# FFN prologue reworked: both halves' inverse-RMS factors computed together in one small PSUM bank, with matching changes to bank marking, weight-refill timing and the pacing of the background modulation work

A Trainium2 kernel in Tile, reviewed for correctness before it was run.

## The reference

~~~python
import math
import jax, jax.numpy as jnp
from jax import lax
import numpy as np
D_MODEL = 1024
BATCH = 1
SEQ = 512
DEPTH = 2
GRID_W = 64
CTX_LEN = 256
D_MIX = D_MODEL
CONV_W = D_MIX // 4
CONV_GROUPS = 4
CONV_K = 31
GLA_W = D_MIX // 4
GLA_HEADS = 4
GLA_DV = GLA_W // GLA_HEADS
GLA_DK = GLA_DV // 2
GLA_RANK = 16
GLA_GATE_NORM = 16.0
GLA_CHUNK = 64
ATT_W = D_MIX - CONV_W - GLA_W
HEAD_DIM = 64
N_HEADS = ATT_W // HEAD_DIM
N_KV_HEADS = 2
Q_BLOCK = 128
ROPE_BASE = 10000.0
ROT_FREQS = HEAD_DIM // 4
D_FF = 2816
N_MOD = 9
EPS = 1e-6
IN_SIZES = (CONV_W, CONV_W, GLA_HEADS * GLA_DK, GLA_HEADS * GLA_DK, GLA_W, GLA_W,
            GLA_RANK, GLA_RANK, ATT_W, N_KV_HEADS * HEAD_DIM, N_KV_HEADS * HEAD_DIM)
IN_WIDTH = sum(IN_SIZES)
kernel_name = "hymba_style_conv_gla_gqa_macaron_dit"
def rms_norm(x, g):
    xf = x.astype(jnp.float32)
    y = xf * lax.rsqrt(jnp.mean(xf * xf, axis=-1, keepdims=True) + EPS)
    return (y * g.astype(jnp.float32)).astype(x.dtype)
def pre(x, mod, j, g):
    return rms_norm(x, g) * (1 + mod[:, :, 3 * j + 1]) + mod[:, :, 3 * j]
def half_ffn(x, mod, j, g, w1, w2):
    gu = pre(x, mod, j, g) @ w1
    a, u = jnp.split(gu, 2, axis=-1)
    return x + 0.5 * mod[:, :, 3 * j + 2] * ((jax.nn.silu(a) * u) @ w2)
def split_proj(p):
    idx = np.cumsum(np.array(IN_SIZES))[:-1].tolist()
    return jnp.split(p, idx, axis=-1)
def conv_module(a, gate, w_dw, b_dw, g, b):
    h = a * jax.nn.sigmoid(gate)
    h = lax.conv_general_dilated(h, w_dw[:, None, :].astype(h.dtype), window_strides=(1,),
                                 padding=[(CONV_K // 2, CONV_K // 2)],
                                 dimension_numbers=('NWC', 'WIO', 'NWC'),
                                 feature_group_count=CONV_W) + b_dw
    B, T, C = h.shape
    hf = h.astype(jnp.float32).reshape(B, T, CONV_GROUPS, C // CONV_GROUPS)
    mu = jnp.mean(hf, axis=-1, keepdims=True)
    var = jnp.mean(jnp.square(hf - mu), axis=-1, keepdims=True)
    hf = ((hf - mu) * lax.rsqrt(var + EPS)).reshape(B, T, C) * g + b
    return jax.nn.silu(hf).astype(a.dtype)
def gla_inputs(p, w_gate, b_gate):
    B, T, _ = p[2].shape
    f = lambda t, d: t.astype(jnp.float32).reshape(B, T, GLA_HEADS, d)
    q = f(p[2], GLA_DK) * (GLA_DK ** -0.5)
    k = f(p[3], GLA_DK)
    v = f(p[4], GLA_DV)
    la_f = f(jax.nn.log_sigmoid(p[6].astype(jnp.float32) @ w_gate[0].astype(jnp.float32)
                                 + b_gate[0].astype(jnp.float32)) / GLA_GATE_NORM, GLA_DK)
    la_b = f(jax.nn.log_sigmoid(p[7].astype(jnp.float32) @ w_gate[1].astype(jnp.float32)
                                 + b_gate[1].astype(jnp.float32)) / GLA_GATE_NORM, GLA_DK)
    return q, k, v, la_f, la_b
def gla_chunked(q, k, v, log_a, s0):
    B, T, H, DK = q.shape
    DV = v.shape[-1]
    C = GLA_CHUNK
    N = T // C
    q = q.reshape(B, N, C, H, DK)
    k = k.reshape(B, N, C, H, DK)
    v = v.reshape(B, N, C, H, DV)
    bcum = jnp.cumsum(log_a.reshape(B, N, C, H, DK), axis=2)
    b_last = bcum[:, :, -1]
    q_e = q * jnp.exp(bcum)
    k_e = k * jnp.exp(-bcum)
    k_end = k * jnp.exp(b_last[:, :, None] - bcum)
    mask = jnp.tril(jnp.ones((C, C), dtype=bool))
    att = jnp.where(mask, jnp.einsum('bnihd,bnjhd->bnhij', q_e, k_e), 0.0)
    o = jnp.einsum('bnhij,bnjhv->bnihv', att, v)
    ds = jnp.einsum('bnjhd,bnjhv->bnhdv', k_end, v)
    decay = jnp.exp(b_last)
    def step(s, inp):
        dec, d = inp
        return dec[..., None] * s + d, s
    s_fin, s_start = lax.scan(step, s0, (jnp.moveaxis(decay, 1, 0), jnp.moveaxis(ds, 1, 0)))
    s_start = jnp.moveaxis(s_start, 0, 1)
    o = o + jnp.einsum('bnihd,bnhdv->bnihv', q_e, s_start)
    return o.reshape(B, T, H, DV), s_fin
def gla_bidir(q, k, v, la_f, la_b, s0_f, s0_b):
    flip = lambda t: jnp.flip(t, axis=1)
    o_f, s_f = gla_chunked(q, k, v, la_f, s0_f)
    o_b, s_b = gla_chunked(flip(q), flip(k), flip(v), flip(la_b), s0_b)
    return o_f + flip(o_b), s_f, s_b
def gla_output(o, r, g):
    B, T = r.shape[:2]
    on = rms_norm(o, g).reshape(B, T, GLA_W)
    return (on * jax.nn.silu(r.astype(jnp.float32))).astype(r.dtype)
def rope2d(x, cos, sin):
    B, T, H, HD = x.shape
    xr = x.reshape(B, T, H, 2, 2, HD // 4)
    x1, x2 = xr[..., 0, :], xr[..., 1, :]
    c, s = cos[:, None], sin[:, None]
    out = jnp.stack([x1 * c - x2 * s, x2 * c + x1 * s], axis=-2)
    return out.reshape(B, T, H, HD).astype(x.dtype)
def group_q(q):
    B, T, H, HD = q.shape
    return (q * (HD ** -0.5)).reshape(B, T, N_KV_HEADS, H // N_KV_HEADS, HD)
def attend(qi, k, v):
    s = jnp.einsum('bqkgd,bskd->bkgqs', qi, k).astype(jnp.float32)
    p = jax.nn.softmax(s, axis=-1).astype(v.dtype)
    return jnp.einsum('bkgqs,bskd->bqkgd', p, v)
def attention_latent(q, k_all, v_all):
    B, S = q.shape[:2]
    nb = S // Q_BLOCK
    qg = group_q(q)
    qb = jnp.moveaxis(qg.reshape(B, nb, Q_BLOCK, *qg.shape[2:]), 1, 0)
    o = lax.map(lambda qi: attend(qi, k_all, v_all), qb)
    return jnp.moveaxis(o, 0, 1).reshape(B, S, ATT_W)
def token_mix(hx, hc, cos, sin, w_in, w_out, w_dw, b_dw, cn_g, cn_b, w_gate, b_gate,
              gla_g, qn_g, kn_g, last):
    B, S, _ = hx.shape
    L = hc.shape[1]
    px = split_proj(hx @ w_in)
    pc = split_proj(hc @ w_in)
    conv_x = conv_module(px[0], px[1], w_dw, b_dw, cn_g, cn_b)
    qx, kx, vx, lfx, lbx = gla_inputs(px, w_gate, b_gate)
    qc, kc, vc, lfc, lbc = gla_inputs(pc, w_gate, b_gate)
    zeros = jnp.zeros((B, GLA_HEADS, GLA_DK, GLA_DV), jnp.float32)
    o_c, s_f, s_b = gla_bidir(qc, kc, vc, lfc, lbc, zeros, zeros)
    o_x, _, _ = gla_bidir(qx, kx, vx, lfx, lbx, s_f, s_b)
    gla_x = gla_output(o_x, px[5], gla_g)
    aqx = rope2d(rms_norm(px[8].reshape(B, S, N_HEADS, HEAD_DIM), qn_g), cos, sin)
    akx = rope2d(rms_norm(px[9].reshape(B, S, N_KV_HEADS, HEAD_DIM), kn_g), cos, sin)
    avx = px[10].reshape(B, S, N_KV_HEADS, HEAD_DIM)
    akc = rms_norm(pc[9].reshape(B, L, N_KV_HEADS, HEAD_DIM), kn_g)
    avc = pc[10].reshape(B, L, N_KV_HEADS, HEAD_DIM)
    k_all = jnp.concatenate([akc, akx], axis=1)
    v_all = jnp.concatenate([avc, avx], axis=1)
    att_x = attention_latent(aqx, k_all, v_all)
    y_x = jnp.concatenate([conv_x, gla_x, att_x], axis=-1) @ w_out
    if last:
        return y_x, None
    conv_c = conv_module(pc[0], pc[1], w_dw, b_dw, cn_g, cn_b)
    gla_c = gla_output(o_c, pc[5], gla_g)
    aqc = rms_norm(pc[8].reshape(B, L, N_HEADS, HEAD_DIM), qn_g)
    att_c = attend(group_q(aqc), akc, avc).reshape(B, L, ATT_W)
    y_c = jnp.concatenate([conv_c, gla_c, att_c], axis=-1) @ w_out
    return y_x, y_c
def layer(x, ctx, mod_x, mod_c, cos, sin, g_norm, w_ffn_in, w_ffn_out, w_in, w_out, w_dw, b_dw,
          cn_g, cn_b, w_gate, b_gate, gla_g, qn_g, kn_g, last):
    x = half_ffn(x, mod_x, 0, g_norm[0], w_ffn_in[0], w_ffn_out[0])
    ctx = half_ffn(ctx, mod_c, 0, g_norm[0], w_ffn_in[0], w_ffn_out[0])
    hx = pre(x, mod_x, 1, g_norm[1])
    hc = pre(ctx, mod_c, 1, g_norm[1])
    y_x, y_c = token_mix(hx, hc, cos, sin, w_in, w_out, w_dw, b_dw, cn_g, cn_b, w_gate, b_gate,
                         gla_g, qn_g, kn_g, last)
    x = x + mod_x[:, :, 5] * y_x
    x = half_ffn(x, mod_x, 2, g_norm[2], w_ffn_in[1], w_ffn_out[1])
    if not last:
        ctx = ctx + mod_c[:, :, 5] * y_c
        ctx = half_ffn(ctx, mod_c, 2, g_norm[2], w_ffn_in[1], w_ffn_out[1])
    return x, ctx
def setup_inputs(seed: int = 0) -> dict:
    key = jax.random.key(seed)
    ks = jax.random.split(key, 20)
    nrm = lambda k, shape, s: jax.random.normal(k, shape, jnp.float32) * s
    D = D_MODEL
    return {
        "x": nrm(ks[0], (BATCH, SEQ, D), 1.0),
        "c": nrm(ks[1], (BATCH, D), 1.0),
        "ctx": nrm(ks[2], (BATCH, CTX_LEN, D), 1.0),
        "c_ctx": nrm(ks[3], (D,), 1.0),
        "w_ada": nrm(ks[4], (DEPTH, D, N_MOD * D), 0.5 * D ** -0.5),
        "b_ada": nrm(ks[5], (DEPTH, N_MOD * D), 0.02),
        "g_norm": 1.0 + nrm(ks[6], (DEPTH, 3, D), 0.02),
        "w_ffn_in": nrm(ks[7], (DEPTH, 2, D, 2 * D_FF), D ** -0.5),
        "w_ffn_out": nrm(ks[8], (DEPTH, 2, D_FF, D), D_FF ** -0.5),
        "w_in": nrm(ks[9], (DEPTH, D, IN_WIDTH), D ** -0.5),
        "w_out": nrm(ks[10], (DEPTH, D_MIX, D), D_MIX ** -0.5),
        "w_dw": nrm(ks[11], (DEPTH, CONV_K, CONV_W), CONV_K ** -0.5),
        "b_dw": nrm(ks[12], (DEPTH, CONV_W), 0.02),
        "conv_norm_g": 1.0 + nrm(ks[13], (DEPTH, CONV_W), 0.02),
        "conv_norm_b": nrm(ks[14], (DEPTH, CONV_W), 0.02),
        "w_gla_gate": nrm(ks[15], (DEPTH, 2, GLA_RANK, GLA_HEADS * GLA_DK), GLA_RANK ** -0.5),
        "b_gla_gate": nrm(ks[16], (DEPTH, 2, GLA_HEADS * GLA_DK), 0.1),
        "gla_norm_g": 1.0 + nrm(ks[17], (DEPTH, GLA_HEADS, GLA_DV), 0.02),
        "q_norm_g": 1.0 + nrm(ks[18], (DEPTH, HEAD_DIM), 0.02),
        "k_norm_g": 1.0 + nrm(ks[19], (DEPTH, HEAD_DIM), 0.02),
    }
def reference(x, c, ctx, c_ctx, w_ada, b_ada, g_norm, w_ffn_in, w_ffn_out, w_in, w_out, w_dw, b_dw,
              conv_norm_g, conv_norm_b, w_gla_gate, b_gla_gate, gla_norm_g, q_norm_g, k_norm_g):
    B, S, D = x.shape
    rows_n = S // GRID_W
    row = jnp.repeat(jnp.arange(rows_n), GRID_W).astype(jnp.float32)
    col = jnp.tile(jnp.arange(GRID_W), rows_n).astype(jnp.float32)
    freqs = ROPE_BASE ** (-jnp.arange(ROT_FREQS, dtype=jnp.float32) / ROT_FREQS)
    ang = jnp.stack([row[:, None] * freqs, col[:, None] * freqs], axis=1)
    cos, sin = jnp.cos(ang), jnp.sin(ang)
    sc = jax.nn.silu(c)
    scc = jax.nn.silu(c_ctx)
    for i in range(DEPTH):
        last = i == DEPTH - 1
        mod_x = (sc @ w_ada[i] + b_ada[i]).reshape(B, 1, N_MOD, D)
        mod_c = (scc @ w_ada[i] + b_ada[i]).reshape(1, 1, N_MOD, D)
        x, ctx = layer(x, ctx, mod_x, mod_c, cos, sin, g_norm[i], w_ffn_in[i], w_ffn_out[i],
                       w_in[i], w_out[i], w_dw[i], b_dw[i], conv_norm_g[i], conv_norm_b[i],
                       w_gla_gate[i], b_gla_gate[i], gla_norm_g[i], q_norm_g[i], k_norm_g[i], last)
    return x
_drawn_inputs = setup_inputs
def setup_inputs(seed=0):
    import zlib
    import numpy as np
    out = dict(_drawn_inputs(seed))
    spreads = {}
    factors = {'ctx': 2.811,
     'g_norm': 6.318,
     'b_dw': 43.465,
     'conv_norm_g': 64.0,
     'conv_norm_b': 64.0,
     'b_gla_gate': 8.0,
     'gla_norm_g': 8.0,
     'q_norm_g': 8.0,
     'k_norm_g': 8.0}
    for name, (base, spread) in spreads.items():
        noise = np.random.default_rng([zlib.crc32(name.encode()), seed]).standard_normal(out[name].shape)
        drawn = base * np.exp(spread * noise) if base else spread * noise
        out[name] = __import__('jax').numpy.asarray(drawn.astype(out[name].dtype))
    for name, factor in factors.items():
        out[name] = (out[name] * factor).astype(out[name].dtype)
    return out
~~~

## The kernel before

This version passed the check below.

Parts that the change does not touch are left out, as marked.

~~~python
import collections
import itertools
from contextlib import ExitStack
import concourse.bass as bass
import concourse.tile as tile
from concourse import mybir
from concourse._compat import with_exitstack
F32 = mybir.dt.float32
F32R = mybir.dt.float32r
I32 = mybir.dt.int32
AF = mybir.ActivationFunctionType
ALU = mybir.AluOpType
AX = mybir.AxisListType
PSUM = bass.MemoryType.PSUM
P = 128
D = 1024
KT = D // P
NX = 512
NCT = 256
T = NX + NCT
DEPTH = 2
FT = 22
N_MOD = 9
CONV_K = 31
EPS = 1e-6
TOKW = 416
O_BADA = 0
O_GN = 72
O_WDW = O_GN + 24
O_BDW = O_WDW + 62
O_CNG = O_BDW + 2
O_CNB = O_CNG + 2
O_GLG = O_CNB + 2
O_QN = O_GLG + 2
O_KN = O_QN + 1
CSTS = O_KN + 1
O_WG = CSTS
CSTW = O_WG + 256
G_ID = 0
G_CEN = 128
G_HM = 256
G_SEL = 260
G_UM = 262
G_ONE = 390
G_SEV = 391
GLBS = 394
G_UF = 394
G_UB = G_UF + 128
G_SF = G_UF + 256
G_SB = G_UF + 384
G_COS = G_UF + 512
G_SIN = G_COS + 512
GLBW = G_SIN + 512
SEGX = (0, NX)
SEGC = (NX, NCT)
SLOTS = {"a": 4, "b": 4, "c": 2, "d": 6, "A": 8, "E": 5, "F": 4, "v": 1, "q": 2, "m": 4}
HOLD = 2
ORDER = ['k001k1coos2oo2r', 'k101ock0o2323soro']
PD = [0, 1, 0, 1, 2, 2, 2, 2]
GN = [13, 16, 18, 19, 22, 24]
PC = [0, 1, 0, 1, 1, 1, 1, 0]
TAPS = 16
TP = 0
CP = 6
NS = [1, 4, 5]
APS = 0
FS = [2, 2]
FP = 1
FN = 2
FSTEP = 1
AM = 0
LA = 2
HEADS = 4
RAW = 4
RING = 5
DRAW = 2
DRING = 3
@with_exitstack
def backbone_kernel(ctx: ExitStack, tc: tile.TileContext, xT_d, cT_d, wada_d, w1_d, w2_d, wt_d, wk_d, wo_d,
                    cst_d, glb_d, out_d):
    nc = tc.nc
    const = ctx.enter_context(tc.tile_pool(name="const", bufs=1))
    wp = ctx.enter_context(tc.tile_pool(name="wp", bufs=1))
    sp = ctx.enter_context(tc.tile_pool(name="sp", bufs=1))
    sm = ctx.enter_context(tc.tile_pool(name="sm", bufs=4))
    big = ctx.enter_context(tc.tile_pool(name="big", bufs=2, space=PSUM))
    sml = ctx.enter_context(tc.tile_pool(name="sml", bufs=2, space=PSUM))
    park = ctx.enter_context(tc.tile_pool(name="park", bufs=1, space=bass.MemoryType.DRAM))
    glb = const.tile([P, GLBS], F32, name="glb")
    cst = [const.tile([P, CSTS], F32, name=f"cst{l}") for l in range(DEPTH)]
    mods = [const.tile([P, 2, N_MOD * KT], F32, name=f"mods{l}") for l in range(DEPTH)]
    gs = [const.tile([P, 2, 3 * KT], F32, name=f"gs{l}") for l in range(DEPTH)]
    spad = const.tile([P, 2 * KT + 30], F32, name="spad")
# ... lines 94 to 101 left out
    def slot(tag, name, shape=(P, T), dt=F32):
        return sp.tile(list(shape), dt, tag=tag, name=name, bufs=SLOTS[tag[0]])
# ... lines 104 to 107 left out
    def bigt(name):
        return big.tile([P, 1024], F32, tag="big", name=name)
    def smlt(name, shape=(P, 512), tag="sml"):
        return sml.tile(list(shape), F32, tag=tag, name=name, bufs=2 if tag == "sml" else 1)
    def load(src, n=1024):
        r = wp.tile([P, 1024], F32, tag="raw", name="raw", bufs=RAW)
        nc.sync.dma_start(out=r[:, :n], in_=src)
        return r
    def load_half(src):
        r = wp.tile([P, 512], F32, tag="rawd", name="rawd", bufs=DRAW)
        nc.sync.dma_start(out=r[:, :src.shape[1]], in_=src)
        return r
    def unit(src, tag="w"):
        n = src.shape[1]
        w = wp.tile([P, 2, 512], F32R, tag=tag, name=tag, bufs=RING if tag == "w" else DRING)
        split(w[:, 0, :n], w[:, 1, :n], src)
        return w[:, 0], w[:, 1]
    def load_split(src, n=512):
        r = load(src, 2 * n)
        u = [unit(r[:, i * n:(i + 1) * n], ("w", "wd")[i]) for i in range(2)]
        return lambda k: tuple(v[:, k % 4 * P:(k % 4 + 1) * P] for v in u[k // 4])
    def split(hi, lo, src):
        nc.scalar.copy(out=hi, in_=src)
        nc.vector.tensor_tensor(out=lo, in0=src, in1=hi.bitcast(F32), op=ALU.subtract)
    def rsqrt(v, n):
        y = sm.tile([P, 12], F32, tag="rsq_y", name="rsq_y")[:, :n]
        nv = sm.tile([P, 12], F32, tag="rsq_n", name="rsq_n")[:, :n]
        a = sm.tile([P, 12], F32, tag="rsq_a", name="rsq_a")[:, :n]
# ... lines 136 to 144 left out
        return y
    def ada_out(l, m, ks, nv, src):
        n = len(ks)
        c = m * KT + ks[0]
# ... lines 149 to 157 left out
    def ada(l, todo):
        work = [(m, half, b) for m in todo for half in range(2) for b in range(2)]
        def fetch(m, half, b):
            rs = [slot("m", "adaw", (P, 512)) for _ in range(4)]
            for k, r in enumerate(rs):
# ... lines 163 to 166 left out
        for i, (m, half, b) in enumerate(work):
# ... lines 168 to 175 left out
            if b == 1:
# ... lines 177 to 180 left out
                yield
                ps = smlt("adapt", tag="ao")
                for s in range(4):
                    nc.tensor.matmul(out=ps[:, 2 * s:2 * s + 2], lhsT=a[:, s * P:(s + 1) * P], rhs=sev,
                                     start=True, stop=True, skip_group_check=True)
                ada_out(l, m, range(4 * half, 4 * half + 4), nv, lambda v: ps[:, v:8:2])
            yield
    def ada_first(l):
# ... lines 189 to 195 left out
        tags = iter(["a2"] * 4 + ["b2"] * 4 + ["d2"] * 6 + ["a1"] * 4 + ["b1"] * 4 + ["d1"] * 6 + ["E"] * 4)
        for half in range(2):
            for m in (1, 0):
                tag = "pj" if m > half else "ao"
                ps = smlt("adaps", tag=tag)
                for b in range(2):
                    rs = [slot(next(tags), "adaw", (P, 512)) for _ in range(4)]
                    for k, r in enumerate(rs):
                        nc.sync.dma_start(out=r, in_=wada_d[l, m, 4 * b + k, :, half * 512:(half + 1) * 512])
                    for k, r in enumerate(rs):
                        nc.tensor.matmul(out=ps[32 * k:32 * k + 32, :], lhsT=spad[:, 2 * (4 * b + k):][:, :32], rhs=r,
                                         start=b == 0, stop=b == 1, skip_group_check=True, tile_position=(0, 32 * k))
                a = slot("q", "adasb", (P, 512))
                nc.scalar.copy(out=a, in_=ps)
                ps = smlt("adapt", tag=tag)
                for s in range(4):
                    nc.tensor.matmul(out=ps[:, 2 * s:2 * s + 2], lhsT=a[:, s * P:(s + 1) * P], rhs=sev,
                                     start=True, stop=True, skip_group_check=True)
                ada_out(l, m, range(4 * half, 4 * half + 4), 2, lambda v: ps[:, v:8:2])
            yield
    def chain(*gens):
        for g in gens:
            yield from g
    def advance(gen, n=1):
        for _ in range(n):
            if next(gen, StopIteration) is StopIteration:
                return
    xt = [None] * KT
    class Stats:
        def __init__(self):
            self.acc = {}
            self.last = {}
            self.n = collections.Counter()
        def square(self, seg, k):
            t0, n = seg
            self.n[t0] += 1
            if self.n[t0] == 1:
                self.acc[t0] = slot("m", "acc", (P, 512))
                nc.scalar.activation(out=self.acc[t0][:, :n], in_=xt[k][:, t0:t0 + n], func=AF.Square)
                return False
            s = slot("m", "sq", (P, 512))
            nc.scalar.activation(out=s[:, :n], in_=xt[k][:, t0:t0 + n], func=AF.Square)
            if self.n[t0] < KT:
                nc.gpsimd.tensor_tensor(out=self.acc[t0][:, :n], in0=self.acc[t0][:, :n], in1=s[:, :n], op=ALU.add)
                return False
            self.last[t0] = s
            return True
        def spread(self, seg, st=None):
            t0, n = seg
            nt = n // P
            srcs = [self.acc[t0][:, :n], self.last[t0][:, :n]]
            if st is None:
                st = bigt("st")
                self.rb = rb = st[:, 512:1024]
            else:
                self.rb, st = st[:, :n], st[:, n:]
                rb = self.rb
            for i, src in enumerate(srcs):
                for t in range(nt):
                    nc.tensor.matmul(out=st[:, t:t + 1], lhsT=src[:, t * P:(t + 1) * P], rhs=ones,
                                     start=(i == 0 and t == 0), stop=(i == len(srcs) - 1 and t == nt - 1), skip_group_check=True)
            var = sm.tile([P, 4], F32, tag="var", name="var")
            nc.vector.tensor_scalar(out=var[:, :nt], in0=st[:, :nt], scalar1=1.0 / D, scalar2=EPS,
                                    op0=ALU.mult, op1=ALU.add)
            r = rsqrt(var[:, :nt], nt)
            yield
            for t in range(nt):
                nc.tensor.transpose(out=rb[:, t * P:(t + 1) * P], in_=r[:, t:t + 1].to_broadcast([P, P]),
                                    identity=ident)
            yield
    class Norm(Stats):
        def __init__(self, l, j, g):
# ... lines 268 to 270 left out
            self.pending = iter(())
        def feed(self, seg, k, j):
            done = self.square(seg, k)
            if seg == SEGX:
                advance(self.pending, PD[j])
            if done:
                advance(self.pending, KT)
                self.pending = self.finish(seg)
                if seg == SEGX:
                    advance(self.pending, KT + 2)
        def finish(self, seg):
            l, j = self.l, self.j
            t0, n = seg
            v = 0 if t0 < NX else 1
            if self.hh is None:
                self.hh, self.hl = htiles(self.g, "n")
            yield from self.spread(seg)
            rb = self.rb
            for k in range(KT):
                a = slot("F", "nrm")
                hi, lo = self.hh[k][:, t0:t0 + n], self.hl[k][:, t0:t0 + n]
                shift = mods[l][:, v, 3 * j * KT + k:3 * j * KT + k + 1]
                nc.vector.scalar_tensor_tensor(out=a[:, :n], in0=xt[k][:, t0:t0 + n],
                                               scalar=gs[l][:, v, j * KT + k:j * KT + k + 1], in1=rb[:, :n],
                                               op0=ALU.mult, op1=ALU.mult)
                nc.scalar.activation(out=hi, in_=a[:, :n], func=AF.Identity, bias=shift)
                nc.vector.scalar_tensor_tensor(out=lo, in0=a[:, :n], scalar=shift, in1=hi.bitcast(F32), op0=ALU.add,
                                               op1=ALU.subtract)
                yield
    class Combos(Stats):
        TAGS = {"b": ["a2"] * 4 + ["b2"] * 4, "13": ["d2"] * 4 + ["c1"] * 2 + ["d1"] * 2, "24": ["a1"] * 4 + ["b1"] * 4,
                "22": ["d1"] * 4}
        def __init__(self, l, j, nh, room, apart=False):
            super().__init__()
            self.apart = apart
            self.l, self.j, self.nh, self.w = l, j, nh, nh + 2
            self.r = slot("v", "rinv", (P, 2, self.w))
            nc.gpsimd.memset(self.r[:, :, nh:], 1.0)
            self.factor = [self.factors(0)]
            self.x = {n: [None] * 4 for n in ("11", "21", "22", "T1", "T2", "T3", "T4")}
            self.b, self.room = {}, ("F", room)
            self.have = collections.Counter()
            self.steps = 0
            self.todo = []
        def half(self, h):
            return (h * self.nh, self.nh)
        def parts(self, h):
            a, b = h * self.nh, (h + 1) * self.nh
            return [(t, n, v) for t, n, v in ((a, min(b, NX) - a, 0), (max(a, NX), b - max(a, NX), 1)) if n > 0]
        def feed(self, h, k, j):
            if self.square(self.half(h), k) and h == 0:
                self.later(2, lambda: advance(self.factor[0]))
                self.later(5, lambda: advance(self.factor[0], 2))
            l, nh = self.l, self.nh
            i, p = divmod(k, 4)
            if (h, p) not in self.b:
                self.b[h, p] = slot(self.room[h], f"h{h}", (P, 2, self.w))
            a = self.b[h, p]
            for t, n, v in self.parts(h):
                o = t - h * nh
                nc.scalar.activation(out=a[:, i, o:o + n], in_=xt[k][:, t:t + n], func=AF.Copy,
                                     scale=gs[l][:, v, self.j * KT + k:self.j * KT + k + 1])
            c = 3 * self.j * KT + k
            nc.scalar.copy(out=a[:, i, nh:], in_=mods[l][:, v, c:c + 1].to_broadcast([P, 2]))
            self.have[h, p] += 1
            if self.apart and h == 0:
                if i == 0:
                    self.x["11"][p], self.x["21"][p] = zip(*[[v[:, e] for e in range(2)] for v in (
                        slot(t, "xb" + c, (P, 2, self.w), F32R) for t, c in zip(self.TAGS["b"][2 * p:], "hl"))])
                split(*self.x[("11", "21")[i]][p], a[:, i])
            elif self.have[h, p] == 2:
                self.combine(h, p)
            self.step()
        def later(self, n, act):
            self.todo.append((self.steps + n, act))
        def step(self):
            self.steps += 1
            due = [t for t in self.todo if t[0] < self.steps]
            self.todo = [t for t in self.todo if t[0] >= self.steps]
            for _, act in sorted(due, key=lambda t: t[0]):
                act()
        def factors(self, h, st=None):
            yield from self.spread(self.half(h), st)
            nc.scalar.copy(out=self.r[:, h, :self.nh], in_=self.rb[:, :self.nh])
            yield
        def pair(self, lag, name, src, tags, names, p):
            shape = (P, len(names), self.w)
            made = []
            def high():
                made.extend(slot(t, name + "hl"[i], shape, F32R) for i, t in enumerate(tags))
                nc.scalar.copy(out=made[0], in_=src)
                for e, n in enumerate(names):
                    self.x[n][p] = made[0][:, e], made[1][:, e]
            def low():
                nc.vector.tensor_tensor(out=made[1], in0=src, in1=made[0].bitcast(F32), op=ALU.subtract)
            self.later(lag, high)
            self.later(lag + 1, low)
        def combine(self, h, p):
            a = self.b[h, p]
# ... lines 370 to 375 left out
            def sums():
                t.append(slot("E", "t13", (P, 2, self.w)))
                nc.vector.tensor_tensor(out=t[0][:, 0], in0=a[:, 0], in1=b[:, 0], op=ALU.subtract)
                nc.gpsimd.tensor_tensor(out=b[:, 0], in0=a[:, 1], in1=t[0][:, 0], op=ALU.subtract)
                nc.vector.tensor_tensor(out=t[0][:, 1], in0=a[:, 1], in1=a[:, 0], op=ALU.subtract)
                nc.gpsimd.tensor_tensor(out=b[:, 1], in0=b[:, 1], in1=b[:, 0], op=ALU.subtract)
                self.pair(1, "xt", t[0], tags["13"], ("T1", "T3"), p)
            self.later(1, sums)
            self.single(2, a, p)
            self.pair(3, "xt", b, tags["24"], ("T2", "T4"), p)
        def single(self, lag, a, p):
            made = []
            def high():
                made.append(slot(self.TAGS["22"][p], "x22", (P, 2, self.w), F32R))
                nc.scalar.copy(out=made[0][:, 0], in_=a[:, 1])
                self.x["22"][p] = made[0][:, 0], made[0][:, 1]
            def low():
                nc.vector.tensor_tensor(out=made[0][:, 1], in0=a[:, 1], in1=made[0][:, 0].bitcast(F32),
                                        op=ALU.subtract)
            self.later(lag, high)
            self.later(lag + 1, low)
    def mm3(outs, w, m, segs, first, last):
        for o, (t0, n) in zip(outs, segs):
            nc.tensor.matmul(out=o, lhsT=w[0], rhs=m[0][:, t0:t0 + n], start=first, stop=False)
        for o, (t0, n) in zip(outs, segs):
            nc.tensor.matmul(out=o, lhsT=w[0], rhs=m[1][:, t0:t0 + n], start=False, stop=False)
        for o, (t0, n) in zip(outs, segs):
            nc.tensor.matmul(out=o, lhsT=w[1], rhs=m[0][:, t0:t0 + n], start=False, stop=last)
    def add_gated(l, mod, d, seg, o):
        t0, n = seg
        for a, b, v in ((t0, min(t0 + n, NX), 0), (max(t0, NX), t0 + n, 1)):
            if b > a:
                x = xt[d][:, a:b]
                nc.vector.scalar_tensor_tensor(out=x, in0=o[:, a - t0:b - t0],
                                               scalar=mods[l][:, v, mod * KT + d:mod * KT + d + 1],
                                               in1=x, op0=ALU.mult, op1=ALU.add)
    def plan():
        last = FT // 2 - 1
        seq = [("h1", f) for f in range(HEADS)] + [("h2", f) for f in range(HEADS)]
        downs = collections.deque(("d", c, d) for c in range(last - 1) for d in range(KT))
        late = []
        def add(f, r):
            seq.append(("p", f, r))
            seq.extend(late)
# ... lines 420 to 438 left out
    PLAN = plan()
    class Feed:
        def __init__(self, l, i):
# ... lines 442 to 447 left out
            self.dearly = True
        def fill(self, n):
            if self.early:
                self.early = False
# ... lines 452 to 483 left out
        def ups(self, l, i):
# ... lines 485 to 493 left out
            def sums(f):
# ... lines 495 to 497 left out
                s1[f] = slot("q", "s1", (P, 512))
                pool(s1[f], ru[:, lo], ru[:, hi], ALU.add)
                pool(ru[:, lo], ra[:, lo], ru[:, lo])
                if f < HEADS:
                    pool(ra[:, lo], s1[f], ra[:, lo])
                    pool(ra[:, hi], ra[:, hi], ra[:, lo])
            def one(f, r):
                ra, ru = raws["u", f]
                if r == 0:
                    u = unit(ra[:, lo])
                    pool(ra[:, lo], s1[f], ra[:, lo])
                elif r == 1:
                    u = unit(ra[:, hi])
                    pool(ra[:, hi], ra[:, hi], ra[:, lo])
                else:
                    u = unit({2: s1[f], 3: ra[:, lo], 4: ru[:, lo], 5: ra[:, hi], 6: ru[:, hi]}[r])
                return u
            stage(HEADS - 1)
            yield
            for item in PLAN:
                if item[0] == "h1":
                    yield unit(raws["h", item[1]][0][:, lo])
                elif item[0] == "h2":
                    u = unit(raws["h", item[1]][0][:, hi])
                    if item[1] == 0:
                        stage(HEADS)
                    yield u
                    if item[1] == 1:
                        stage(HEADS + 1)
                    elif item[1] == 3:
                        sums(0)
                        sums(1)
                elif item[0] == "p":
                    f, r = item[1:]
                    if f > 1 and r == (2 if f < HEADS else 0):
                        stage(HEADS + f + (f < FT - 1))
                    sums(f)
                    yield one(f, r)
                    if r == 4 and f % 2 == 1 and f + 2 == FT - 1:
                        stage(HEADS + f + 1)
                        sums(f + 1)
                    elif r == 4 and f > 1 and f + 1 < FT:
                        sums(f + 1)
            rs = []
            for n, (f, c) in enumerate([(FT - 1, lo)] + [(f, hi) for f in range(FT - 4, FT)]):
                rs.append(load(w2_d[l, i, f, :, c], 512))
                if n:
                    yield unit(rs.pop(0)[:, :512])
            yield unit(rs.pop(0)[:, :512])
    ends_of = {}
    def ffn(l, i, cb, segs, fill, after, feed, nxt, between=None):
        j = 2 * i
        nh, wd = cb.nh, cb.w
        x = cb.x
        rf = [cb.r[:, h] for h in range(2)]
        n1 = [(a - nh, n, v) for a, n, v in cb.parts(1)]
        ends = ends_of[l, i]
        held = [0]
        def release(n):
            feed.fill(held[0])
            held[0] = n
        def prod(o, b, start, post=None):
            (hi, lo), = feed.get(1)
            for p in range(4):
                ws = slice(p * P, (p + 1) * P)
                for e, (w, m) in enumerate(((hi, b[p][0]), (hi, b[p][1]), (lo, b[p][0]))):
                    nc.tensor.matmul(out=o, lhsT=w[:, ws], rhs=m, start=start and p == 0 and e == 0,
                                     stop=p == 3 and e == 2, skip_group_check=True)
            if post is not None:
                post()
            release(1)
        add = lambda out, a, b: nc.vector.tensor_tensor(out=out, in0=a, in1=b, op=ALU.add)
        mul = lambda out, a, b: nc.vector.tensor_tensor(out=out, in0=a, in1=b, op=ALU.mult)
        silu = lambda a, bias: nc.scalar.activation(out=a, in_=a, func=AF.Silu, bias=bias)
        gate = lambda u, bias, v: nc.vector.scalar_tensor_tensor(out=u, in0=u, scalar=bias, in1=v, op0=ALU.add,
                                                                 op1=ALU.mult)
        steps = 2 + 6 * fill[1]
        early = 7 if (l, i) == (0, 0) else 0
        ticks = [0, 0]
        def tick():
            ticks[0] += 1
            n, first = ticks[0], 2 * HEADS + 8
            if n <= first:
                n = max(early * n // first, ticks[1])
            else:
                n = min(steps, early + (steps - early) * (n - first) // 190)
            advance(fill[0], n - ticks[1])
            ticks[1] = n
        class Up:
            def __init__(self, f, e, banks):
                self.f, self.banks = f, banks
                self.y = slot("F", "upy", (P, 2, wd))
                self.z = slot("F", "upz", (P, 2, wd))
                self.own = e is None
                self.v0 = self.y[:, 0] if e is None else e[:, 1]
                if e is not None:
                    nc.scalar.copy(out=banks[0], in_=e[:, 0])
            def product(self, r):
                a, b, c, d = self.banks
                y, z, v0 = self.y, self.z, self.v0
                o, name = ((a, "11"), (b, "21"), (d, "T1"), (a, "T2"), (a, "T3"), (c, "22"), (a, "T4"))[r]
                prod(o, x[name], r in (0, 2))
                if r == 0:
                    nc.scalar.copy(out=b, in_=a)
                elif r == 1:
                    mul(v0, b, rf[0])
                elif r == 2:
                    nc.scalar.copy(out=z[:, 1], in_=d)
                    if b is not None and self.own:
                        silu(v0[:, :nh], v0[:, nh:nh + 1])
                elif r == 3:
                    add(c, a, z[:, 1])
                elif r == 4:
                    add(z[:, 1], a, z[:, 1])
                    mul(z[:, 1], z[:, 1], rf[1])
                elif r == 5:
                    mul(y[:, 1], c, rf[1])
                else:
                    for t, n, v in n1:
                        silu(y[:, 1, t:t + n], (y[:, 1] if v else v0)[:, nh:nh + 1])
                    mul(z[:, 0], a, rf[0])
                    gate(z[:, 0, :nh], z[:, 0, nh:nh + 1], v0[:, :nh])
                    for t, n, v in n1:
                        gate(z[:, 1, t:t + n], z[:, v, nh:nh + 1], y[:, 1, t:t + n])
            def pair(self):
                t = ("E", "c2", "E", "d2")[self.f % 4]
                gh = slot(t, "gh", (P, 2, nh), F32R)
                gl = slot(t, "gl", (P, 2, nh), F32R)
                split(gh, gl, self.z[:, :, :nh])
                return tuple(v.rearrange("p a n -> p (a n)") for v in (gh, gl))
        def down_part(o, w, g, d, seg, qs):
# ... lines 629 to 631 left out
        def down_seg(w, g, d, seg, tag):
            o = smlt("dn", tag=tag)
            down_part(o, w, g, d, seg, range(len(w)))
            add_gated(l, 3 * j + 2, d, seg, o)
        flip = itertools.cycle(["sml", "pj", "sml"])
        w = [None]
        def down(g, d):
            if d % 4 == 0:
                w[0] = feed.dget(2)
            for seg in segs:
                down_seg(w[0], g, d, seg, next(flip))
            if d % 4 == 3:
                feed.dfill(2)
        def tail(g):
            release(0)
            w = [feed.dget(3) + feed.get(1), feed.get(4)]
            for e, seg in enumerate(ends):
                for n, d in enumerate(range(KT) if e == 0 else (4, 5, 0, 6, 1, 7, 2, 3)):
                    if e == 0 and d == 0:
                        o = [smlt("dn", tag=t) for t in ("sml", "pj")]
                        for v in range(2):
                            down_part(o[v], w[0], g, v, seg, (0, 1))
                    if e == 0 and d < 2:
                        down_part(o[d], w[0], g, d, seg, (2, 3))
                        add_gated(l, 3 * j + 2, d, seg, o[d])
                    else:
                        down_seg(w[d // 4], g, d, seg, ("sml", "pj", "sml", "ao")[d % 4])
                    if nxt is not None and e == 1 and n == 2:
                        nxt.dfill(0)
                        nxt.fill(0)
                    if nxt is not None and e == 1 and n in (5, 6):
                        nxt.fill(2 if n == 5 else RING - 2)
                    after(seg, d, n)
        with tc.manual_schedule():
            head = {}
            t0 = bigt("up")
            for f in range(HEADS):
                o = t0[:, :wd] if f == 3 else smlt("up", tag=("sml", "sml", "pj")[f])[:, :wd]
                e = slot(("c2", "c2", "d2", "d2")[f], "head", (P, 2, wd))
                head[f] = e, o
                prod(o, x["11"], True)
                nc.scalar.copy(out=e[:, 0], in_=o)
                if between is not None:
                    continue
                if f == 2:
                    advance(cb.factor[0], 3)
                elif f == 3:
                    t1 = bigt("up")
                    cb.factor.append(cb.factors(1, t1[:, :512]))
                    advance(cb.factor[1])
                cb.step()
                tick()
            if between is not None:
                between()
                advance(fill[0])
                ticks[1] = 1
                advance(cb.factor[0], 3)
                t1 = bigt("up")
                cb.factor.append(cb.factors(1, t1[:, :512]))
                advance(cb.factor[1])
            for f in range(HEADS):
                e, o = head[f]
                prod(o, x["21"], False, lambda: nc.scalar.copy(out=e[:, 1], in_=o))
                cb.step()
                tick()
            while cb.todo:
                cb.step()
            main = [t[:, c:c + wd] for t in (t0, t1) for c in (0, 512)]
            def mark(banks):
                for o in banks:
                    nc.tensor.matmul(out=o, lhsT=x["11"][0][0][:, :P], rhs=x["11"][0][0], start=True, stop=True,
                                     skip_group_check=True)
            mark([main[n] for n in (0, 1, 3)])
            g, ups = {}, {}
            turn = itertools.cycle([(0, 2, 3, 1), (2, 0, 1, 3)])
            value = [head[f][0][:, 1] for f in range(HEADS)]
            def begin(f):
                if f in (1, FT - 1):
                    banks = [smlt("upb", tag=t)[:, :wd] for t in ("sml", "sml", "pj", "ao")[:3 + (f > 1)]]
                    mark(banks)
                    banks[1:1] = [None] * (f == 1)
                else:
                    banks = [main[n] for n in next(turn)]
                if f == FT - 2:
                    advance(fill[0], 1000)
                ups[f] = Up(f, head.pop(f)[0] if f in head else None, banks)
            for item in PLAN[2 * HEADS:]:
                kind, f, *r = item
                if kind == "p":
                    if r[0] == 6 and f in (1, 2):
                        begin(f + 1)
                    if f not in ups:
                        begin(f)
                    ups[f].product(r[0])
                    if 2 * r[0] - 4 + f < HEADS and f < 2:
                        e = value[2 * r[0] - 4 + f]
                        mul(e, e, rf[0])
                        silu(e[:, :nh], e[:, nh:nh + 1])
                    if item == ("p", 1, 2):
                        advance(cb.factor[1], 2)
                        mark(main[2:3])
                    if item in (("p", 0, 3), ("p", 0, 4), ("p", 1, 6)):
                        feed.dfill(DRING // 3)
                    if f < FT - 2:
                        tick()
                elif kind == "g":
                    g[f] = ups.pop(f).pair()
                else:
                    down((g[2 * f], g[2 * f + 1]), r[0])
                    tick()
            tail([g[f] for f in range(FT - 4, FT)])
    PJ = ("pj", "ao")
    SWAP = [(i + 16) % 32 for i in range(32)]
    def col(l, o):
        return cst[l][:, o:o + 1]
    def mix(l, nm, last, gr, new_norm, ends, feed):
        hh, hl = nm.hh, nm.hl
        o_ = "2"
        gB, gC, gG, gD = "d" + o_, "a" + o_, "b" + o_, "c" + o_
        own = [SEGX] if last else [SEGX, SEGC]
        both = [SEGX, SEGC]
        no = sum(n for _, n in own)
        nto = no // P
        def proj(m, segs, evac, step=KT, tag=None):
            w = load_split(wt_d[l, m])
            for seg in segs:
                p = smlt("pj", tag=tag) if tag else pjt("pj")
                for k in range(KT):
                    mm3([p[:, :seg[1]]], w(k), (hh[k], hl[k]), [seg], k == 0, k == KT - 1)
                    if (k + 1) % step == 0 and k < KT - 1:
                        yield
                evac(p[:, :seg[1]], slice(seg[0], seg[0] + seg[1]))
                yield
        def pair(a, b, *more):
            todo = (a, b) + more
            gens = [proj(m, [SEGC, SEGX] if segs == both else segs, ev, 1) for m, segs, ev in todo]
            for g, (_, segs, _) in zip(gens, todo):
                if segs == both:
                    advance(g, KT)
            for _ in range(KT):
                advance(gens[0])
                advance(gens[1])
            for g in gens[2:]:
                advance(g, KT)
        flip = itertools.count()
        solo = []
        def pjt(name):
            return smlt(name, tag=PJ[1 if solo else next(flip) % 2])
        def run(gen):
            for _ in gen:
                pass
        def stats(src, nt, st):
            st = st[:, :16].rearrange("p (t h) -> p t h", h=2)
            for t in range(nt):
                nc.tensor.matmul(out=st[:, t, :], lhsT=src[:, t * P:(t + 1) * P], rhs=sel2, start=True, stop=True)
            return st
        def inv_rms(st, nt):
            var = sm.tile([P, 12], F32, tag="var12", name="var12")
            nc.vector.tensor_scalar(out=var[:, :2 * nt], in0=st[:, :nt, :].rearrange("p t h -> p (t h)"),
                                    scalar1=1.0 / 64, scalar2=EPS, op0=ALU.mult, op1=ALU.add)
            return rsqrt(var[:, :2 * nt], 2 * nt)
        def spread(r, nt):
            rb = bigt("spread")
            w = slot("F", "rexp", (P, 12, 64))
            nc.scalar.copy(out=w[:, :2 * nt, :], in_=r.unsqueeze(2).to_broadcast([P, 2 * nt, 64]))
# ... lines 797 to 800 left out
        pk = park.tile([P, KT, T], F32, name=f"park{l}", tag=f"park{l}")
        for k in range(KT):
            nc.sync.dma_start(out=pk[:, k, :no], in_=xt[k][:, :no])
        csn = wp.tile([P, 1024], F32, tag="raw", name="csn", bufs=RAW)
# ... lines 805 to 856 left out
        for t in range(6):
# ... lines 858 to 860 left out
            gk = sm.tile([P, 32], F32, tag="gk", name="gk")
# ... lines 862 to 900 left out
        for d in range(2):
# ... lines 902 to 906 left out
            dc = sm.tile([P, 12], F32, tag=f"dec{d}", name=f"dec{d}", bufs=1)
# ... lines 908 to 1002 left out
        def rope(x, sh):
# ... lines 1004 to 1006 left out
            nc.vector.tensor_tensor(out=x[:, :NX], in0=x[:, :NX], in1=sh[:, :NX], op=ALU.add)
        def copy_rows(dst, d0, src, s0, n):
            nc.sync.dma_start(out=dst[d0:d0 + 64, :n].bitcast(F32), in_=src[s0:s0 + 64, :n].bitcast(F32))
        K2, Q2, NRQ = [], {}, {}
# ... lines 1011 to 1031 left out
        def queries(m, step=KT):
# ... lines 1033 to 1045 left out
            NRQ[m] = sm.tile([P, 12], F32, tag=f"rq{m}", name=f"rq{m}", bufs=1)
# ... lines 1047 to 1118 left out
        def scores(m, t, e):
            ks, k0, nk = keys(t)
            if (t, e) == (0, 0):
                sums[m] = sm.tile([P, 12], F32, tag="sums", name="sums", bufs=2)
# ... lines 1123 to 1131 left out
            mn = sm.tile([P, 1], F32, tag="mn", name="mn")
# ... lines 1133 to 1299 left out
def _layout(inputs):
# ... lines 1301 to 1326 left out
    for l in range(DEPTH):
# ... lines 1328 to 1333 left out
        c[:, O_QN] = np.tile(g["q_norm_g"][l], 2)
        c[:, O_KN] = np.tile(g["k_norm_g"][l], 2)
# ... lines 1336 to 1367 left out
def kernel(**inputs):
# ... lines 1369 to 1373 left out
    for name, a in _layout(inputs).items():
        arrays[f"in_{name}_dram"] = a
        args.append(nc.dram_tensor(f"in_{name}_dram", a.shape, mybir.dt.from_np(a.dtype), kind="ExternalInput").ap())
    args.append(nc.dram_tensor("out_0_dram", (P, KT, NX), F32, kind="ExternalOutput").ap())
# ... lines 1378 to 1383 left out
~~~

## The change

The change replaces the two per-half factor generators, which borrowed banks of the large PSUM pool, with one generator. It sums the squares of both halves into spare columns of the "ao" bank, runs a single `rsqrt` over all token tiles, and broadcasts each half back through the same bank. That leaves both "up" tiles free from the start, so all four main banks can be marked together after the head. The background modulation steps are moved behind the factor work, and two weight refills in the first products are postponed to even out the load on the engines.

~~~diff
--- before.py
+++ after.py
@@ -239,18 +239,14 @@
                 nc.gpsimd.tensor_tensor(out=self.acc[t0][:, :n], in0=self.acc[t0][:, :n], in1=s[:, :n], op=ALU.add)
                 return False
             self.last[t0] = s
             return True
-        def spread(self, seg, st=None):
+        def spread(self, seg):
             t0, n = seg
             nt = n // P
             srcs = [self.acc[t0][:, :n], self.last[t0][:, :n]]
-            if st is None:
-                st = bigt("st")
-                self.rb = rb = st[:, 512:1024]
-            else:
-                self.rb, st = st[:, :n], st[:, n:]
-                rb = self.rb
+            st = bigt("st")
+            self.rb = rb = st[:, 512:1024]
             for i, src in enumerate(srcs):
                 for t in range(nt):
                     nc.tensor.matmul(out=st[:, t:t + 1], lhsT=src[:, t * P:(t + 1) * P], rhs=ones,
                                      start=(i == 0 and t == 0), stop=(i == len(srcs) - 1 and t == nt - 1), skip_group_check=True)
@@ -305,9 +301,9 @@
             self.apart = apart
             self.l, self.j, self.nh, self.w = l, j, nh, nh + 2
             self.r = slot("v", "rinv", (P, 2, self.w))
             nc.gpsimd.memset(self.r[:, :, nh:], 1.0)
-            self.factor = [self.factors(0)]
+            self.factor = self.factors()
             self.x = {n: [None] * 4 for n in ("11", "21", "22", "T1", "T2", "T3", "T4")}
             self.b, self.room = {}, ("F", room)
             self.have = collections.Counter()
             self.steps = 0
@@ -317,11 +313,9 @@
         def parts(self, h):
             a, b = h * self.nh, (h + 1) * self.nh
             return [(t, n, v) for t, n, v in ((a, min(b, NX) - a, 0), (max(a, NX), b - max(a, NX), 1)) if n > 0]
         def feed(self, h, k, j):
-            if self.square(self.half(h), k) and h == 0:
-                self.later(2, lambda: advance(self.factor[0]))
-                self.later(5, lambda: advance(self.factor[0], 2))
+            self.square(self.half(h), k)
             l, nh = self.l, self.nh
             i, p = divmod(k, 4)
             if (h, p) not in self.b:
                 self.b[h, p] = slot(self.room[h], f"h{h}", (P, 2, self.w))
@@ -348,11 +342,28 @@
             due = [t for t in self.todo if t[0] < self.steps]
             self.todo = [t for t in self.todo if t[0] >= self.steps]
             for _, act in sorted(due, key=lambda t: t[0]):
                 act()
-        def factors(self, h, st=None):
-            yield from self.spread(self.half(h), st)
-            nc.scalar.copy(out=self.r[:, h, :self.nh], in_=self.rb[:, :self.nh])
+        def factors(self):
+            nh, nt = self.nh, self.nh // P
+            st = smlt("st", tag="ao")
+            s = st[:, 512 - 2 * nt:]
+            srcs = [(i, h, v[h * nh]) for i, v in enumerate((self.acc, self.last)) for h in range(2)]
+            for i, h, src in srcs:
+                for t in range(nt):
+                    c = h * nt + t
+                    nc.tensor.matmul(out=s[:, c:c + 1], lhsT=src[:, t * P:(t + 1) * P], rhs=ones, start=i == 0 and c == 0,
+                                     stop=i == 1 and c == 2 * nt - 1, skip_group_check=True)
+            var = sm.tile([P, 12], F32, tag="var12", name="var12")[:, :2 * nt]
+            nc.vector.tensor_scalar(out=var, in0=s, scalar1=1.0 / D, scalar2=EPS, op0=ALU.mult, op1=ALU.add)
+            r = rsqrt(var, 2 * nt)
+            for h in range(2):
+                yield
+                for t in range(nt):
+                    c = h * nt + t
+                    nc.tensor.transpose(out=st[:, t * P:(t + 1) * P], in_=r[:, c:c + 1].to_broadcast([P, P]),
+                                        identity=ident)
+                nc.scalar.copy(out=self.r[:, h, :nh], in_=st[:, :nh])
             yield
         def pair(self, lag, name, src, tags, names, p):
             shape = (P, len(names), self.w)
             made = []
@@ -552,21 +563,23 @@
         rf = [cb.r[:, h] for h in range(2)]
         n1 = [(a - nh, n, v) for a, n, v in cb.parts(1)]
         ends = ends_of[l, i]
         held = [0]
-        def release(n):
-            feed.fill(held[0])
-            held[0] = n
-        def prod(o, b, start, post=None):
+        def release(n, now=True):
+            if now:
+                feed.fill(held[0])
+                held[0] = 0
+            held[0] += n
+        def prod(o, b, start, post=None, now=True):
             (hi, lo), = feed.get(1)
             for p in range(4):
                 ws = slice(p * P, (p + 1) * P)
                 for e, (w, m) in enumerate(((hi, b[p][0]), (hi, b[p][1]), (lo, b[p][0]))):
                     nc.tensor.matmul(out=o, lhsT=w[:, ws], rhs=m, start=start and p == 0 and e == 0,
                                      stop=p == 3 and e == 2, skip_group_check=True)
             if post is not None:
                 post()
-            release(1)
+            release(1, now)
         add = lambda out, a, b: nc.vector.tensor_tensor(out=out, in0=a, in1=b, op=ALU.add)
         mul = lambda out, a, b: nc.vector.tensor_tensor(out=out, in0=a, in1=b, op=ALU.mult)
         silu = lambda a, bias: nc.scalar.activation(out=a, in_=a, func=AF.Silu, bias=bias)
         gate = lambda u, bias, v: nc.vector.scalar_tensor_tensor(out=u, in0=u, scalar=bias, in1=v, op0=ALU.add,
@@ -575,11 +588,11 @@
         early = 7 if (l, i) == (0, 0) else 0
         ticks = [0, 0]
         def tick():
             ticks[0] += 1
-            n, first = ticks[0], 2 * HEADS + 8
+            n, first = ticks[0], HEADS + 10
             if n <= first:
-                n = max(early * n // first, ticks[1])
+                n = max(early * (n - first + 10) // 10, ticks[1])
             else:
                 n = min(steps, early + (steps - early) * (n - first) // 190)
             advance(fill[0], n - ticks[1])
             ticks[1] = n
@@ -595,9 +608,9 @@
             def product(self, r):
                 a, b, c, d = self.banks
                 y, z, v0 = self.y, self.z, self.v0
                 o, name = ((a, "11"), (b, "21"), (d, "T1"), (a, "T2"), (a, "T3"), (c, "22"), (a, "T4"))[r]
-                prod(o, x[name], r in (0, 2))
+                prod(o, x[name], r in (0, 2), None, (self.f, r) not in ((1, 4), (0, 5)))
                 if r == 0:
                     nc.scalar.copy(out=b, in_=a)
                 elif r == 1:
                     mul(v0, b, rf[0])
@@ -663,36 +676,31 @@
                         nxt.fill(2 if n == 5 else RING - 2)
                     after(seg, d, n)
         with tc.manual_schedule():
             head = {}
-            t0 = bigt("up")
+            t0, t1 = bigt("up"), bigt("up")
             for f in range(HEADS):
                 o = t0[:, :wd] if f == 3 else smlt("up", tag=("sml", "sml", "pj")[f])[:, :wd]
                 e = slot(("c2", "c2", "d2", "d2")[f], "head", (P, 2, wd))
                 head[f] = e, o
                 prod(o, x["11"], True)
                 nc.scalar.copy(out=e[:, 0], in_=o)
                 if between is not None:
                     continue
-                if f == 2:
-                    advance(cb.factor[0], 3)
-                elif f == 3:
-                    t1 = bigt("up")
-                    cb.factor.append(cb.factors(1, t1[:, :512]))
-                    advance(cb.factor[1])
+                if f == 3:
+                    advance(cb.factor)
                 cb.step()
                 tick()
             if between is not None:
                 between()
+                advance(cb.factor)
                 advance(fill[0])
                 ticks[1] = 1
-                advance(cb.factor[0], 3)
-                t1 = bigt("up")
-                cb.factor.append(cb.factors(1, t1[:, :512]))
-                advance(cb.factor[1])
             for f in range(HEADS):
                 e, o = head[f]
                 prod(o, x["21"], False, lambda: nc.scalar.copy(out=e[:, 1], in_=o))
+                if f > 1:
+                    advance(cb.factor)
                 cb.step()
                 tick()
             while cb.todo:
                 cb.step()
@@ -700,9 +708,10 @@
             def mark(banks):
                 for o in banks:
                     nc.tensor.matmul(out=o, lhsT=x["11"][0][0][:, :P], rhs=x["11"][0][0], start=True, stop=True,
                                      skip_group_check=True)
-            mark([main[n] for n in (0, 1, 3)])
+            mark(main)
+            advance(cb.factor)
             g, ups = {}, {}
             turn = itertools.cycle([(0, 2, 3, 1), (2, 0, 1, 3)])
             value = [head[f][0][:, 1] for f in range(HEADS)]
             def begin(f):
@@ -726,11 +735,8 @@
                     if 2 * r[0] - 4 + f < HEADS and f < 2:
                         e = value[2 * r[0] - 4 + f]
                         mul(e, e, rf[0])
                         silu(e[:, :nh], e[:, nh:nh + 1])
-                    if item == ("p", 1, 2):
-                        advance(cb.factor[1], 2)
-                        mark(main[2:3])
                     if item in (("p", 0, 3), ("p", 0, 4), ("p", 1, 6)):
                         feed.dfill(DRING // 3)
                     if f < FT - 2:
                         tick()
~~~

## The check

The check is the build for the chip, then a run in the instruction-level simulator with its race detector on. The run must end, and the outputs must be finite and agree with the reference within bounds. The ways it can end:

A. it passes
B. a data race: two accesses to the same memory (SBUF, PSUM or DRAM) that nothing orders, a PSUM bank conflict among them
C. a semaphore race: a wait that different increments can meet, or an increment or clear that is not ordered with a wait and can change what the wait sees
D. deadlock or hang: instructions wait on each other for ever, whether the build finds the cycle, the simulator stops, or the run times out
E. NaN or inf turns up in an output or on the way
F. wrong values: finite, but they differ from the reference by more than the check allows
G. a read of memory that was never written or still holds another tile's data, or an access out of bounds
H. the build refuses the kernel: no space, an operand or instruction that the hardware rules do not allow, or a check of the builder such as low-precision accumulation
I. the chip stops the program with an error

## The review, before the run

**Accumulation in `st`.** For nh=384, nt=3 and `s` is columns 506–511. For nh=256, `s` is columns 508–511. The transposes fill columns 0 to nh-1, so the two ranges never overlap.

Only the first matmul has `start`. It clears the whole bank's written bits, so the other i=0 columns overwrite and the i=1 pass adds. This matches the Trainium skill's PSUM page on zero regions. `st` is a whole bank, so no other group shares it.

The dictionary keys 0 and `nh` match `half(h)`. The matmul and transpose forms are the ones the old code used.

**Order within the bank.** PE sums → DVE `tensor_scalar` on `s` → `rsqrt` → transposes, which need `r`. The half-1 transposes overwrite columns that the ACT copy of half 0 read, and Tile tracks that WAR.

**Generator count.** Advance 1 does the sums. Advances 2 and 3 (f=2, 3 of the second head loop) write `self.r` for h=0 and h=1. Advance 4, after `mark(main)`, only finishes the generator. The first use of `rf[0]` is in the p items, after all of these.

**"ao" has one slot (least trusted place).** `ada` puts its "adapt" tile on "ao", and its hidden accumulation tile very probably sits there too. An `ada` matmul placed between advances 1 and 3 would wait on a bank whose last use lies behind it on PE, which is a deadlock.
- If (0,0) ran without `between`, ticks would number 5–8 in the second loop. `7*(7-4)//10 = 2` would then put `ada`'s second step at f=2, before advance 3.
- The surviving code points the other way. `ada_first` yields per half, and its second half uses only "ao" (`"pj" if m > half else "ao"`), because the head holds "pj". `apart` splits k<4 on its own. So (0,0) runs with `between`.
- In that case the first head loop does not tick, `ticks[1] = 1`, and n=1..4 in the second loop give `max(7*(n-4)//10, 1) = 1`. The second step comes at n=7, after the bank is released.
- Every other FFN has `early = 0` and takes no step before n=15.

**"m" has four slots.** acc and last of both halves now stay live until the sums, which is exactly four. While half 1 is squared there are acc0, last0, acc1 and one rotating `sq`, whose reader precedes the next write in program order. The old code already reached four for the first feeds of half 1. `advance(fill[0])`, which by its step count appears to be the adaw fetch, now follows `advance(cb.factor)`, so its four tiles have room. A hidden "m" tile of `mix` living late into half 1 would break this; none is visible.

**Up banks.** `t1` is first written by `mark(main)`, so the earlier `bigt` call takes no slot. `main[0]` is marked after the f=3 head copy. Nothing writes `main[2]` between the mark and `begin(2)`, so the bits that seeded accumulation needs remain set.

**Weight ring.** Ready units run at 4 of 5. Even if (1,4) and (0,5) are adjacent, ready falls to 3, then 2. The next product takes one and refills three, back to 4. Live count there: 1 ready, 1 in use, 3 freed, which makes 5. `release(0)` in the tail still drains `held`.

**Pacing.** The gate modulation (m=2) appears to complete at step 7, now n=14 against 16 before, so it is ready earlier for the downs. "q" holds one `adasb` and at most one `s1` at those steps. About 208 ticks cover 14+190, and `advance(fill[0], 1000)` backs that up.

**Shapes and numerics.** `var12` and the `rsqrt` tiles are 12 wide against 6 columns used. The arithmetic per token is unchanged. No column is read unwritten: `s` and `st[:, :nh]` are both fully written.

**Leftover references.** No visible code still indexes `cb.factor[...]` or passes a second argument to `Stats.spread`.

Chances: A 82%, B 2%, C 1%, D 9%, E 1%, F 2%, G 1%, H 2%, I 0%.

Forecast: A

## The result

The version passed the check.

## An earlier try

An earlier version of this change read memory that it had not written, or went out of bounds:

~~~text
RuntimeError: Attempt to read data for sbuf tensor mods0_78 (id: 9) accessed memory that's uninitialized
~~~

From that version to this one:

~~~diff
--- before.py
+++ after.py
@@ -558,62 +558,64 @@
     ends_of = {}
     def ffn(l, i, cb, segs, fill, after, feed, nxt, between=None):
         j = 2 * i
         nh, wd = cb.nh, cb.w
         x = cb.x
         rf = [cb.r[:, h] for h in range(2)]
         n1 = [(a - nh, n, v) for a, n, v in cb.parts(1)]
         ends = ends_of[l, i]
         held = [0]
-        def release(n):
-            feed.fill(held[0])
-            held[0] = n
-        def prod(o, b, start, post=None):
+        def release(n, now=True):
+            if now:
+                feed.fill(held[0])
+                held[0] = 0
+            held[0] += n
+        def prod(o, b, start, post=None, now=True):
             (hi, lo), = feed.get(1)
             for p in range(4):
                 ws = slice(p * P, (p + 1) * P)
                 for e, (w, m) in enumerate(((hi, b[p][0]), (hi, b[p][1]), (lo, b[p][0]))):
                     nc.tensor.matmul(out=o, lhsT=w[:, ws], rhs=m, start=start and p == 0 and e == 0,
                                      stop=p == 3 and e == 2, skip_group_check=True)
             if post is not None:
                 post()
-            release(1)
+            release(1, now)
         add = lambda out, a, b: nc.vector.tensor_tensor(out=out, in0=a, in1=b, op=ALU.add)
         mul = lambda out, a, b: nc.vector.tensor_tensor(out=out, in0=a, in1=b, op=ALU.mult)
         silu = lambda a, bias: nc.scalar.activation(out=a, in_=a, func=AF.Silu, bias=bias)
         gate = lambda u, bias, v: nc.vector.scalar_tensor_tensor(out=u, in0=u, scalar=bias, in1=v, op0=ALU.add,
                                                                  op1=ALU.mult)
         steps = 2 + 6 * fill[1]
         early = 7 if (l, i) == (0, 0) else 0
         ticks = [0, 0]
         def tick():
             ticks[0] += 1
-            n, first = ticks[0], 2 * HEADS + 14
+            n, first = ticks[0], HEADS + 10
             if n <= first:
-                n = max(early * (n - first + 12) // 12, ticks[1])
+                n = max(early * (n - first + 10) // 10, ticks[1])
             else:
                 n = min(steps, early + (steps - early) * (n - first) // 190)
             advance(fill[0], n - ticks[1])
             ticks[1] = n
         class Up:
             def __init__(self, f, e, banks):
                 self.f, self.banks = f, banks
                 self.y = slot("F", "upy", (P, 2, wd))
                 self.z = slot("F", "upz", (P, 2, wd))
                 self.own = e is None
                 self.v0 = self.y[:, 0] if e is None else e[:, 1]
                 if e is not None:
                     nc.scalar.copy(out=banks[0], in_=e[:, 0])
             def product(self, r):
                 a, b, c, d = self.banks
                 y, z, v0 = self.y, self.z, self.v0
                 o, name = ((a, "11"), (b, "21"), (d, "T1"), (a, "T2"), (a, "T3"), (c, "22"), (a, "T4"))[r]
-                prod(o, x[name], r in (0, 2))
+                prod(o, x[name], r in (0, 2), None, (self.f, r) not in ((1, 4), (0, 5)))
                 if r == 0:
                     nc.scalar.copy(out=b, in_=a)
                 elif r == 1:
                     mul(v0, b, rf[0])
                 elif r == 2:
                     nc.scalar.copy(out=z[:, 1], in_=d)
                     if b is not None and self.own:
                         silu(v0[:, :nh], v0[:, nh:nh + 1])
                 elif r == 3:
~~~

## Which parts matter

Each of these was run through the same check:

- the change without its part at lines 243 to 252 (from `def spread(self, seg, st=None):`) of the kernel before: passed the check

## Why

**Pacing of the modulation work.** This is the part the earlier try bears on. In the first FFN, a down product ends in `add_gated(l, 3 * j + 2, d, seg, o)`, which reads modulation 2 from `mods[0]`. That modulation is written by `ada_out`, which here runs as `fill[0]` is advanced: once after `between()` if that is given, then by `tick()`, and to the end when unit `FT - 2` begins. Engine ordering cannot help if the read comes first in the code.

The deadline can be counted. The review's reading that (0,0) runs with `between` gives 4 ticks in the second head loop. The heads already hold products 0 and 1, so units 0 and 1 need five more products each, with one tick per product. A down needs `g[0]` and `g[1]`, so at least 14 ticks come before it, which is `HEADS + 10`. Without `between` there would be 18.

- Passing version: `early * (n - first + 10) // 10` reaches 2 at n=7, 4 at n=10, 5 at n=12 and 7 at n=14. All seven early steps are done before any down, wherever `PLAN` puts it.
- Kernel before: `7n // 16` reaches 4 at n=10 and 7 at n=16. From the fourth step on, the new schedule is never later.
- Earlier try: `first` was 22, so `7(n-10) // 12` gave only 2 at n=14, 4 at n=17 and 7 at n=22. It stopped on an uninitialised read of `mods0_78`.

The same diff also postpones the weight refill. A refill does not write `mods`, so reading the code points to the pacing formula; no run separates the two edits. The message does not name the column that was read.

**Sums of squares.** `start=i == 0 and c == 0` clears the bank's written bits once. Every other first-pass column overwrites, and the second pass adds. The Trainium skill's page "PSUM — Partial Sum Buffer" states that a starting matmul clears the bits of the whole bank. A second start for half 1 in the last-square pass would drop earlier partial sums and leave finite but wrong factors (not run). The sums sit in the last `2 * nt` columns and the transposes in the first `nh`, so they do not overlap. Half 1's transposes reuse half 0's columns after the ACT copy, a hazard Tile tracks.

**The single "ao" slot.** The factor tile is last used at the third advance, in the second head loop at f=3. `ada`'s second step comes at n=7, after the four head ticks. Had that step used "ao" between the first and third advances, the later tile would have waited on a bank whose remaining PE work follows it in code. The pass shows that no such cycle forms; which hidden `ada` step first takes "ao" is not shown.

**Up banks.** `mark(main)` follows the f=3 head copy that reads `main[0]`. Unit 0 starts at product 2, so its second bank, `main[2]`, stays unwritten until `begin(2)` seeds it. The marked bits therefore survive for the seeded accumulation.

**Refills.** `held[0] += n` keeps a postponed unit in the count. Assigning `held[0] = n` there would lose one refill each time (not run).

**`spread`.** Putting back its optional argument also passed. The passing version takes no second argument, so no call passes one, and that edit only removes an unused branch.

The slot counts of tag "m" and of the weight ring rest on the pass and on lines left out.

## On a chip

The simulator pass leaves open whether the new pacing is faster on a chip and whether the chip's arithmetic stays within the bounds; nothing shown measures either. The PSUM skill page says that two engines in one bank and quadrant at once raise an error, so on a chip the shared "ao" bank depends on Tile's ordering of PE, DVE and ACT, which the race detector accepted here.

## The review in hindsight

The forecast was right. The step that counted most was "now n=14 against 16 before, so it is ready earlier for the downs": the earlier try points to this schedule as the place where the area breaks.

That step was thinner than the risk deserved. It compared only the end point with the old version and did not derive the deadline itself. Four head ticks plus five products each for units 0 and 1 make 14, exactly `HEADS + 10`, which closes the question without `PLAN`, provided that seven steps do complete modulation 2, which rests on lines left out.

The review put its least trust in the "ao" slot and gave an unwritten read 1%. The earlier try points to the narrow margin in the tick formula instead. The "ao" worry was reasonable and was closed with numbers, but through the inference that (0,0) runs with `between`.

The bank columns, the single `start`, the generator count and the marking of all four banks were worked out correctly. The finding that nothing still passes a second argument to `spread` is borne out by the pass itself, since the new `spread` takes no second argument.

## What to carry to other kernels

When background work is paced by a counter, find the first foreground read of what it writes, count the ticks certain to come before that read, and check that the pace finishes by then. Tile orders conflicting accesses in the order the code gives them, so a producer paced too late can become a read of unwritten memory, as the earlier try's message suggests. When several sums are open at once in separate columns of one PSUM bank, on the same partitions, check that the first matmul there clears the written bits and that no later one does, or, on trn2, that the region was memset to 0 first and no matmul there clears them.
